# A change to a kernel

A Trainium2 kernel in Tile. Each change is traced through the code before it is run; then its result is given, and at the end why.

## The inputs

From the reference program:

~~~python
D_MODEL = 1024
BATCH = 1
SEQ = 256
DEPTH = 4
N_MIXERS = 3
HD = 64
H_MIX = 12
H_MEM = 4
MIX_W = H_MIX * HD
MEM_W = H_MEM * HD
N_MEM = 256
D_FF = 2816
ROPE_THETA = 10000.0
EPS = 1e-6
NEG = -1e30
FORCE = 1e9
RET_H = 6
RET_DK = 64
RET_DV = 128
RET_CHUNK = 128
DSA_H = 12
IDX_H = 8
IDX_D = 64
DSA_TOPK_MAX = 256
Q_BLK = 128
NSA_H = 12
NSA_G = 4
CMP_L = 32
CMP_S = 16
SLC_L = 64
SLC_N_MAX = 16
WIN = 512
SLC_Q_BLK = 16
N_A = (DEPTH + 2) // 3
N_B = (DEPTH + 1) // 3
N_C = DEPTH // 3
RET_SIZES = [RET_H * RET_DK, RET_H * RET_DK, RET_H * RET_DV, RET_H * RET_DV, MEM_W]
DSA_SIZES = [DSA_H * HD, HD, HD, IDX_H * IDX_D, IDX_D, IDX_H, MEM_W]
NSA_SIZES = [NSA_H * HD] + [NSA_G * HD] * 6 + [NSA_H * 3, MEM_W]
RET_COLS = sum(RET_SIZES)
DSA_COLS = sum(DSA_SIZES)
NSA_COLS = sum(NSA_SIZES)
kernel_name = 'hybrid_interleaved_retention_dsa_nsa_macaron'
_drawn_inputs = setup_inputs
def setup_inputs(seed: int = 0) -> dict:
    key = jax.random.key(seed)
    ks = jax.random.split(key, 24)
    f32 = jnp.float32
    def nrm(k, shape, fan_in):
        return jax.random.normal(k, shape, f32) * (fan_in ** -0.5)
    def gain(k, shape):
        return 1.0 + 0.05 * jax.random.normal(k, shape, f32)
    return {
        'x': jax.random.normal(ks[0], (BATCH, SEQ, D_MODEL), f32),
        'mem': jax.random.normal(ks[1], (BATCH, N_MEM, D_MODEL), f32),
        'ffn_norm': gain(ks[2], (DEPTH, 2, D_MODEL)),
        'ffn_w_gate': nrm(ks[3], (DEPTH, 2, D_MODEL, D_FF), D_MODEL),
        'ffn_w_up': nrm(ks[4], (DEPTH, 2, D_MODEL, D_FF), D_MODEL),
        'ffn_w_down': nrm(ks[5], (DEPTH, 2, D_FF, D_MODEL), D_FF),
        'mix_norm': gain(ks[6], (DEPTH, D_MODEL)),
        'w_out': nrm(ks[7], (DEPTH, MIX_W + MEM_W, D_MODEL), MIX_W + MEM_W),
        'mem_norm': gain(ks[8], (DEPTH, D_MODEL)),
        'mem_w_kv': nrm(ks[9], (DEPTH, D_MODEL, 2 * MEM_W), D_MODEL),
        'mem_qn': gain(ks[10], (DEPTH, HD)),
        'mem_kn': gain(ks[11], (DEPTH, HD)),
        'ret_w_in': nrm(ks[12], (N_A, D_MODEL, RET_COLS), D_MODEL),
        'dsa_w_in': nrm(ks[13], (N_B, D_MODEL, DSA_COLS), D_MODEL),
        'dsa_qn': gain(ks[14], (N_B, HD)),
        'dsa_kn': gain(ks[15], (N_B, HD)),
        'nsa_w_in': nrm(ks[16], (N_C, D_MODEL, NSA_COLS), D_MODEL),
        'nsa_qn': gain(ks[17], (N_C, HD)),
        'nsa_kn': gain(ks[18], (N_C, 3, HD)),
        'nsa_cmp_pos_k': 0.1 * jax.random.normal(ks[19], (N_C, CMP_L, HD), f32),
        'nsa_cmp_pos_v': 0.1 * jax.random.normal(ks[20], (N_C, CMP_L, HD), f32),
        'nsa_cmp_wk': nrm(ks[21], (N_C, CMP_L, HD, HD), CMP_L * HD),
        'nsa_cmp_wv': nrm(ks[22], (N_C, CMP_L, HD, HD), CMP_L * HD),
    }
def setup_inputs(seed=0):
    import zlib
    import numpy as np
    out = dict(_drawn_inputs(seed))
    spreads = {}
    factors = {'mem_norm': 4.438,
     'mem_qn': 5.937,
     'mem_kn': 6.04,
     'dsa_qn': 5.957,
     'dsa_kn': 6.41,
     'nsa_qn': 6.382,
     'nsa_kn': 6.835,
     'nsa_cmp_pos_k': 5.347}
    for name, (base, spread) in spreads.items():
        noise = np.random.default_rng([zlib.crc32(name.encode()), seed]).standard_normal(out[name].shape)
        drawn = base * np.exp(spread * noise) if base else spread * noise
        out[name] = __import__('jax').numpy.asarray(drawn.astype(out[name].dtype))
    for name, factor in factors.items():
        out[name] = (out[name] * factor).astype(out[name].dtype)
    return out
~~~

## The kernel

This version passes the check below. Parts that the changes do not touch are left out, as marked.

~~~python
from contextlib import ExitStack
import numpy as np
import concourse.bass as bass
import concourse.tile as tile
from concourse import mybir
F32 = mybir.dt.float32
F32R = mybir.dt.float32r
BF = mybir.dt.bfloat16
AF = mybir.ActivationFunctionType
OP = mybir.AluOpType
AX = mybir.AxisListType
PSUM = bass.MemoryType.PSUM
DEPTH = 4
NEG = -1.0e30
GONE = -3.0e38
EPS = 1e-6
FFN_ORDER = [("g", 0), ("g", 1), ("g", 2), ("g", 3), ("d", 0), ("g", 4), ("g", 5), ("d", 1),
             ("g", 6), ("g", 7), ("d", 2), ("g", 8), ("g", 9), ("d", 3), ("g", 10), ("d", 5), ("d", 4)]
C_CS, C_TRI, C_GI, C_DK, C_CM, C_ANY, C_CCS, C_BM = 0, 256, 384, 390, 396, 524, 525, 653
C_N = 657
B_ID, B_NEG, B_TRI, B_CMP = 0, 128, 256, 512
B_N = 542
def constants():
    f = np.zeros((128, C_N), np.float32)
    inv = np.float32(10000.0) ** (-np.arange(32, dtype=np.float32) / np.float32(32))
    def cs(pos):
        ang = (pos.astype(np.float32)[:, None] * inv[None, :]).astype(np.float64)
        c, s = np.cos(ang), np.sin(ang)
        return np.concatenate([c, c, -s, s], axis=1)
# ... lines 30 to 33 left out
    f[:60, C_BM:C_BM + 4] = np.tile(np.arange(4), 15)[:, None] == np.arange(4)
# ... lines 35 to 43 left out
    b[:, B_TRI + 128:B_TRI + 256] = p[None, :] > p[:, None]
    for t in range(2):
        b[:, B_CMP + 15 * t:B_CMP + 15 * t + 15] = (31 + 16 * np.arange(15))[None, :] > (p + 128 * t)[:, None]
    return f, b.astype(mybir.dt.np(BF))
HALVES = 9
WAIT = {"rq": 2, "rk": 3, "mq": 1, "dq": 1, "ik": 3, "dk": 4, "iq": 1, "nk": 3, "h": 2, "mkv": 4, "m0": 2, "m1": 1,
        "z": 1, "ck": 3, "cv": 4, "g": 1}
FLIP, BACK = (9, 9, 9), 8
RATE = [1, 1]
BOTH = 0
JRATE = 2
CMPAT, MEMAT = (0, 1), (1.5, 1.5)
KEYS = ((0, 2), (1, 3))
TURNS = [(1.7, [6, 7]), (2.8, [0, 1, 2]), (9, [3, 4, 5])]
WARM = 9
A1, A2, A4 = 12, 13, 9
BANKS = {"A": ("A", 4), "B": ("B", 2), "C": ("C", 2)}
CHUNK_DECAY = [float(np.exp(128 * np.log(1.0 - 2.0 ** (-5.0 - h)))) for h in range(6)]
class Net:
    def __init__(self, ctx, tc, a, layers):
        self.tc, self.nc, self.a = tc, tc.nc, a
        self.layers = layers
        def pool(name, **k):
            return ctx.enter_context(tc.tile_pool(name=name, bufs=1, **k))
        self.cp, self.wp, self.ap, self.sp = pool("const"), pool("weights"), pool("act"), pool("small")
        self.ps = pool("psum", space=PSUM)
        self.units, self.raw, self.parts = [], {}, {}
        self.n_fetch = self.n_split = 0
        self.seq, self.due, self.queue, self.rate, self.memkv = [], [], [[], []], [1, 1], {}
        self.ticks = 0
        self.joint, self.open = [], []
        self.st, self.splits = [{}, {}], []
        self.plan()
    def t4(self, shape, name, dt=F32):
        return self.ap.tile(shape, dt, name=name, tag="a4", bufs=A4)
    def t2(self, shape, name, dt=F32):
        return self.ap.tile(shape, dt, name=name, tag="a2", bufs=A2)
    def t1(self, shape, name, dt=F32):
        return self.ap.tile(shape, dt, name=name, tag="a1", bufs=A1)
    def ts(self, n, name):
        if n <= 16:
            return self.sp.tile([128, n], F32, name=name, tag="s16", bufs=40)
        return self.sp.tile([128, n], F32, name=name, tag="s60", bufs=5)
    def bank(self, name, kind):
        tag, bufs = BANKS[kind]
        return self.ps.tile([128, 512], F32, name=name, tag=tag, bufs=bufs)
    def pA(self, name):
        return [self.bank(f"{name}{b}", "A") for b in range(2)]
    def pB(self, name):
        return self.bank(name, "B")
    def pC(self, name):
        return self.bank(name, "C").rearrange("p (a b) -> p a b", a=4)
    def plan(self):
        a = self.a
        def ffn(i, j):
            for kind, u in FFN_ORDER:
                if kind == "g":
                    self.units.append(("w", [a["gu"][i, j, u, 0], a["gu"][i, j, u, 1]], None))
                elif u < 5:
                    self.units.append(("w", [a["dn"][i, j, 2 * u], a["dn"][i, j, 2 * u + 1]], None))
                else:
                    self.units.append(("w", [a["dn"][i, j, 10]], None))
        def memory(i):
            self.units.append(("w", [a["memT"]], None))
            self.units.append(("w", [a["mkv"][i, 0], a["mkv"][i, 1]], i))
            self.seq.append((len(self.units) - 2, 2))
        def both(n, first=0):
            self.seq += [(n, first), (n, 1 - first)]
# ... lines 112 to 138 left out
    def fetch(self):
# ... lines 140 to 144 left out
        for ap in self.units[u][1]:
            n = ap.shape[1]
            r = self.wp.tile([128, n], F32, name="raw", tag="raw", bufs=3)
# ... lines 148 to 153 left out
    def split(self):
# ... lines 155 to 160 left out
        def quarter(b, r, q):
            n = r.shape[1]
            hi = self.wp.tile([128, n // 2], F32R, name="hi", tag="hi", bufs=HALVES)
            lo = self.wp.tile([128, n // 2], F32R, name="lo", tag="lo", bufs=HALVES)
# ... lines 165 to 176 left out
        for b, r in enumerate(self.raw.pop(u)):
            for q in range(2):
                self.splits.append((u, lambda b=b, r=r, q=q: quarter(b, r, q)))
    def split_some(self, n, upto=-1):
        while self.splits and (n > 0 or self.splits[0][0] <= upto):
            self.splits.pop(0)[1]()
            n -= 1
    def advance(self):
        self.fetch()
        self.split()
    def mm3(self, out, ah, al, bh, bl, start, stop):
        mm = self.nc.tensor.matmul
        mm(out, ah, bh, start=start, stop=False)
        mm(out, ah, bl, start=False, stop=False)
        mm(out, al, bh, start=False, stop=stop)
    def project(self, out, s, u, order=range(8)):
        pr = self.parts[u]
        n = pr[0][0].shape[1] // 2
        order = list(order)
        for i, k in enumerate(order):
            wh, wl = pr[k // 2]
            c = slice(k % 2 * n, k % 2 * n + n)
            self.mm3(out[:, :n], s[0][:, k], s[1][:, k], wh[:, c], wl[:, c], i == 0, i == len(order) - 1)
            if i == 3:
                self.tick()
        return n
    def tick(self):
        due, self.due = self.due, []
        for n, fn in due:
            if n <= 1:
                fn()
            else:
                self.due.append((n - 1, fn))
        self.split_some(1 if len(self.splits) < 9 else 2)
        self.ticks += 1
        for t, q in enumerate(self.queue):
            n = self.rate[t]
            for _ in range(int(self.ticks * n) - int((self.ticks - 1) * n)):
                if q:
                    q.pop(0)()
        for _ in range(int(self.ticks * JRATE) - int((self.ticks - 1) * JRATE)):
            self.step()
    def push(self, key, t, first, second=None):
        i = len(self.joint)
        while i and self.joint[i - 1][0] > key:
            i -= 1
        self.joint.insert(i, (key, t, first, second))
    def step(self):
        if self.joint and len(self.open) < 2:
            key, t, first, second = self.joint[0]
            if second is None and any(o[0] == t for o in self.open):
                self.open.pop(0)[1]()
                return
            self.joint.pop(0)
            first()
            if second is not None:
                self.open.append((t, second))
        elif self.open:
            self.open.pop(0)[1]()
    def later(self, n, fn):
        todo = [fn]
        def once():
            while todo:
                todo.pop()()
        self.due.append((n, once))
        return once
    def flush(self, t):
        due, self.due = self.due, []
        for _, fn in due:
            fn()
        while any(o[0] == t for o in self.open) or any(j[1] == t for j in self.joint):
            self.step()
        while self.queue[t]:
            self.queue[t].pop(0)()
            if BOTH and self.queue[1 - t]:
                self.queue[1 - t].pop(0)()
        self.rate[t] = 1
    def rsqrt(self, ss, n, mul, add, name, rows=128):
        nc = self.nc
        m = self.ts(n, name + "_m")
        nc.gpsimd.tensor_scalar(m[:rows], ss, mul, add, op0=OP.mult, op1=OP.add)
        r = self.ts(n, name)
        nc.gpsimd.tensor_tensor(r[:rows], m[:rows], self.neghalf[:rows, :n], op=OP.pow)
        return r
    def norm_half(self, t, g, b, st):
        nc = self.nc
        if b == 0:
            st["s"] = (self.ap.tile([128, 8, 128], F32R, name=f"sh{t}", bufs=1),
                       self.ap.tile([128, 8, 128], F32R, name=f"sl{t}", bufs=1))
# ... lines 266 to 276 left out
    def norm_stats(self, t, st):
        nc = self.nc
        scr = self.t4([128, 1024], "scr")
        ss = self.ts(1, "ss")
        nc.scalar.activation(scr, self.X[t], AF.Square, accum_out=ss)
        r = self.rsqrt(ss, 1, 1.0 / 1024, EPS, "rstd")
        rh = self.ts(1, "rh")
        nc.gpsimd.tensor_scalar(rh, r, 0.5, None, op0=OP.mult)
        r2 = self.ts(1, "r2")
        nc.gpsimd.tensor_tensor(r2, r, r, op=OP.mult)
        st["n"] = (st["s"], r, rh, r2)
    def rope(self, dst, src, cs, heads, name, dup=0):
        nc = self.nc
        c, s = cs
# ... lines 291 to 299 left out
        return a, b
    def head_sq(self, src, heads, scale, name):
        nc = self.nc
        n = heads * 64
        sq = (self.t2 if n > 256 else self.t1)([128, heads, 64], name + "_sq")
        nc.scalar.activation(sq.rearrange("p h d -> p (h d)"), src, AF.Square, scale=scale)
        ss = self.ts(heads, name + "_ss")
        nc.vector.tensor_reduce(ss, sq, axis=AX.X, op=OP.add)
        return ss
    def turn(self, dst, srcs, eng, rows=128):
        nc = self.nc
        p = self.pC("pT")
        for k, s in enumerate(srcs):
            nc.tensor.transpose(p[:, k, :rows], s, self.ident[:rows, :rows])
        if eng == "act":
            nc.scalar.activation(dst, p[:, :len(srcs), :rows], AF.Copy)
        else:
            nc.vector.tensor_copy(dst, p[:, :len(srcs), :rows])
    def group(self, nk, heads, mask, scale, values, out, name):
        nc = self.nc
        nh = len(heads)
        m = nh // 2
        nch = nk // 128
        k = {}
        def weights():
            S = k["S"] = self.pA(name + "_s")
            Sv = [x[:, :m * nk].rearrange("p (m k) -> p m k", k=nk) for x in S]
            for b in range(2):
                if mask is not None:
                    n = mask.shape[1]
                    nc.tensor.matmul(Sv[b][:, :, nk - n:], self.cb[:, B_NEG:B_NEG + 128],
                                     mask[:, None, :].to_broadcast([128, m, n]), start=True, stop=True)
                for h in range(b, nh, 2):
                    nc.tensor.matmul(Sv[b][:, h // 2], heads[h][0](), heads[h][1], start=mask is None, stop=True,
                                     skip_group_check=mask is not None)
            mx = self.ts(nh, "mx")
            nb = self.ts(nh, "nb")
            swap = lambda x: x.rearrange("p (m b) -> p b m", b=2)
            P = k["P"] = self.t4([128, nh, nk], name + "_p")
            for b in range(2):
                nc.vector.tensor_reduce(swap(mx)[:, b], Sv[b], axis=AX.X, op=OP.max)
                nc.vector.scalar_tensor_tensor(swap(nb)[:, b], swap(mx)[:, b], -1.0, swap(scale)[:, b],
                                               op0=OP.mult, op1=OP.mult)
                for h in range(b, nh, 2):
                    nc.scalar.activation(P[:, h], Sv[b][:, h // 2], AF.Exp, bias=nb[:, h:h + 1],
                                         scale=scale[:, h:h + 1])
        def products():
            P = k["P"]
            items = [(h, c) for b in range(2) for h in range(b, nh, 2) for c in range(nch)]
            O = k["S"][0][:, :nh * 65].rearrange("p (h d) -> p h d", d=65)
            for g in range(0, len(items), 4):
                it = items[g:g + 4]
                PT = self.t2([128, 4, 128], name + "_pt")
                self.turn(PT[:, :len(it)], [P[:, h, c * 128:(c + 1) * 128] for h, c in it],
                          "act" if (g // 4) % 2 else "dve")
                for j, (h, c) in enumerate(it):
                    nc.tensor.matmul(O[:, h], PT[:, j], values(c, h), start=c == 0, stop=c == nch - 1)
            den = self.ts(nh, "den")
            nc.vector.reciprocal(den, O[:, :, 64])
            out(O, den)
        return weights, products
    def push_groups(self, t, groups):
        q = self.queue[t]
        for i, (w, p) in enumerate(groups):
            q.append(w)
            if i:
                q.append(groups[i - 1][1])
        q.append(groups[-1][1])
    def y_turn(self, t, ops, y, ks):
        nc = self.nc
        if not ops:
            ops["s"] = (self.ap.tile([128, 8, 128], F32R, name=f"sh{t}", bufs=1),
                        self.ap.tile([128, 8, 128], F32R, name=f"sl{t}", bufs=1))
        st = ops["s"]
        p = self.pC("pT")
        for i, k in enumerate(ks):
            nc.tensor.transpose(p[:, i], y[:, k * 128:(k + 1) * 128], self.ident)
        i = 0
        while i < len(ks):
            j = i + 1
            while j < len(ks) and ks[j] == ks[j - 1] + 1:
                j += 1
            d = slice(ks[i], ks[i] + j - i)
            nc.scalar.activation(st[0][:, d], p[:, i:j], AF.Copy)
            nc.vector.tensor_sub(st[1][:, d], p[:, i:j], st[0][:, d].bitcast(F32))
            i = j
    def mem_chain(self):
        for i in self.layers:
            um = yield
            self.mem_kv(i, um, um + 1)
    def mem_kv(self, i, um, uw):
        nc = self.nc
        mh, ml = zip(*self.parts[um])
        kT = self.t2([128, 2, 256], "mkT")
        V = self.t2([128, 2, 4, 65], "mV")
        self.memkv[i] = kT, V
        nc.gpsimd.memset(V[:, :, :, 64:65], 1.0)
        class Stationary:
            def __init__(self, tiles, c):
                self.t, self.c = [x.rearrange("p (k m) -> p k m", k=4) for x in tiles], c
            def __getitem__(self, key):
                return self.t[key[1] // 4][:, key[1] % 4, self.c]
        for m in range(2):
            p = self.pB("pmkv")
# ... lines 404 to 413 left out
            nc.vector.tensor_reduce(ss, sq, axis=AX.X, op=OP.add)
            rk = self.rsqrt(ss, 4, 1.0 / 64, EPS, "mrk")
            k1 = self.t1([128, 4, 64], "mk1")
            nc.gpsimd.tensor_tensor(k1, k0, rk[:, :, None].to_broadcast([128, 4, 64]), op=OP.mult)
            def turn(k1=k1, c=c):
                pt = self.pC("pT")
                for j in range(2):
                    nc.tensor.transpose(pt[:, j], k1[:, 2 * j:2 * j + 2].rearrange("p h d -> p (h d)"), self.ident)
                nc.scalar.activation(kT[:, :, c], pt[:, :2], AF.Copy, scale=self.mqk[:, i:i + 1])
            self.later(WAIT["mkv"], turn)
            self.tick()
    def mem_query(self, t, i, src, r, y):
        nc = self.nc
        q = self.t1([128, 256], "mq")
        nc.scalar.activation(q, src, AF.Copy, scale=r)
        ss = self.head_sq(src, 4, r, "mq")
        sc = self.rsqrt(ss, 4, 1.0, 64 * EPS, "msc")
        qT = self.t1([128, 2, 128], "mqT")
        ready = self.later(WAIT["mq"], lambda: self.turn(qT, [q[:, :128], q[:, 128:]], "dve"))
        kT, V = self.memkv[i]
        e = lambda h: slice(h % 2 * 64, h % 2 * 64 + 64)
        def query(h):
            ready()
            return qT[e(h), h // 2]
        heads = [(lambda h=h: query(h), kT[e(h), h // 2]) for h in range(4)]
        def out(O, den):
            nc.vector.tensor_mul(y[:, 768:].rearrange("p (h d) -> p h d", d=64), O[:, :, :64],
                                 den[:, :, None].to_broadcast([128, 4, 64]))
        return self.group(256, heads, None, sc, lambda c, h: V[:, c, h], out, "mem")
    def retention(self, t, ops, i, nrm):
        nc, L = self.nc, self.L
        s, r, rh, r2 = nrm
        y = self.t4([128, 1024], f"y{t}")
        cst = self.cf
        que = self.queue[t]
        f = self.ts(6, "rf")
        nc.gpsimd.tensor_scalar(f, cst[:, C_GI:C_GI + 6], r, None, op0=OP.mult)
        f2 = self.ts(6, "rf2")
        nc.gpsimd.tensor_tensor(f2, f, f, op=OP.mult)
        fh = self.ts(6, "rfh")
        nc.gpsimd.tensor_scalar(fh, f, rh, None, op0=OP.mult)
        dk = self.ts(6, "rdk")
        nc.gpsimd.tensor_scalar(dk, cst[:, C_DK:C_DK + 6], r2, None, op0=OP.mult)
        cs = self.cs(t)
        flat = lambda x: x.rearrange("p h d -> p (h d)")
        u = yield
        p = self.pB("p0")
# ... lines 461 to 463 left out
        nc.vector.tensor_add(q, a, b)
        k = self.t2([128, 6, 64], "rk")
        a, b = self.rope(None, p[:, 384:], cs, 2, "rrk")
        nc.gpsimd.tensor_tensor(k[:, :2], a, b, op=OP.add)
        qT = self.t2([128, 3, 128], "rqT")
        self.later(WAIT["rq"], lambda: self.turn(qT, [flat(q[:, 2 * j:2 * j + 2]) for j in range(3)], "act"))
        u = yield
        p = self.pB("p1")
        self.project(p, s, u)
        mem = self.mem_query(t, i, p[:, 256:], r, y)
        a, b = self.rope(None, p[:, :256], cs, 4, "rrk2")
        nc.gpsimd.tensor_tensor(k[:, 2:], a, b, op=OP.add)
        kd = self.t2([128, 6, 64], "rkd")
        nc.gpsimd.tensor_tensor(kd, k, dk[:, :, None].to_broadcast([128, 6, 64]), op=OP.mult)
        kT = self.t2([128, 3, 128], "rkT")
        self.later(WAIT["rk"], lambda: self.turn(kT, [flat(kd[:, 2 * j:2 * j + 2]) for j in range(3)], "act"))
        A = self.t4([128, 2, 3, 128], "rA")
        def inner():
            S = self.pA("rs")
            for b in range(2):
                for h in range(b, 6, 2):
                    e = slice(h % 2 * 64, h % 2 * 64 + 64)
                    nc.tensor.matmul(S[b][:, h // 2 * 128:h // 2 * 128 + 128], kT[e, h // 2], qT[e, h // 2],
                                     start=True, stop=True)
                nc.vector.tensor_mul(A[:, b], S[b][:, :384].rearrange("p (m k) -> p m k", k=128),
                                     cst[:, None, C_TRI:C_TRI + 128].to_broadcast([128, 3, 128]))
        que += [lambda: None] * WAIT["m0"] + [mem[0], inner, mem[1]]
        u = yield
        p = self.pB("p2")
        self.project(p, s, u)
        v = self.t4([128, 768], "rv")
        nc.scalar.activation(v[:, :512], p, AF.Copy)
        u = yield
        p = self.pB("p3")
        self.project(p, s, u)
        nc.scalar.activation(v[:, 512:], p[:, :256], AF.Copy)
        sg = self.t4([128, 768], "rsg")
        th = self.t2([128, 512], "rth")
        nc.scalar.activation(th[:, :256], p[:, 256:], AF.Tanh, scale=rh)
        nc.vector.scalar_tensor_tensor(sg[:, :256], th[:, :256], 1.0, p[:, 256:], op0=OP.add, op1=OP.mult)
        on = self.t4([128, 6, 128], "ron")
        onf = flat(on)
        def outer():
            O = self.pA("ro")
            Ov = lambda h: O[h % 2][:, h // 2 * 128:h // 2 * 128 + 128]
            for h in range(6):
                if t:
                    e = slice(h % 2 * 64, h % 2 * 64 + 64)
                    nc.tensor.matmul(Ov(h), qT[e, h // 2], L["state"][e, h // 2], start=True, stop=False)
                nc.tensor.matmul(Ov(h), A[:, h % 2, h // 2], v[:, h * 128:(h + 1) * 128], start=not t, stop=True)
            if not t:
                state = L["state"] = self.t2([128, 3, 128], "state")
                for j in range(3):
                    pz = self.pC("pT").rearrange("p a b -> p (a b)")
                    nc.tensor.matmul(pz[:, :256], flat(kd[:, 2 * j:2 * j + 2]), v[:, j * 256:j * 256 + 256],
                                     start=True, stop=True)
                    for e in range(2):
# ... lines 521 to 532 left out
            rs = self.rsqrt(va, 6, 1.0, EPS, "rrs")
            sc = self.ts(6, "rsc")
            nc.gpsimd.tensor_tensor(sc, rs, fh, op=OP.mult)
            bi = self.ts(6, "rbi")
            nc.vector.scalar_tensor_tensor(bi, mvv[:, :, 0], -1.0, sc, op0=OP.mult, op1=OP.mult)
            for h in range(6):
                nc.scalar.activation(on[:, h], Ov(h), AF.Identity, bias=bi[:, h:h + 1], scale=sc[:, h:h + 1])
        que.append(outer)
        que.append(lambda: nc.vector.tensor_mul(y[:, :256], onf[:, :256], sg[:, :256]))
        u = yield
        p = self.pB("p4")
        self.project(p, s, u)
        nc.scalar.activation(th, p, AF.Tanh, scale=rh)
        nc.vector.scalar_tensor_tensor(sg[:, 256:], th, 1.0, p, op0=OP.add, op1=OP.mult)
        def last():
            nc.vector.tensor_mul(y[:, 256:768], onf[:, 256:], sg[:, 256:])
            self.y_turn(t, ops, y, [2, 3, 4, 5])
        que += [lambda: self.y_turn(t, ops, y, [6, 7, 0, 1]), last]
    def queries(self, t, p, r, cs, sc, z, qT):
        nc = self.nc
        ss = self.head_sq(p[:, :384], 6, r, "dq")
        rq = self.rsqrt(ss, 6, 1.0, 64 * EPS, "dq")
        nc.gpsimd.tensor_scalar(sc[:, 6 * z:6 * z + 6], rq, r, None, op0=OP.mult)
        q = self.t2([128, 6, 64], "dq")
        a, b = self.rope(None, p[:, :384], cs, 6, "dq")
        nc.vector.tensor_add(q, a, b)
        qt = self.t2([128, 3, 128], "dqT")
        flat = lambda x: x.rearrange("p h d -> p (h d)")
        qT.append((qt, self.later(WAIT["dq"], lambda: self.turn(qt, [flat(q[:, 2 * j:2 * j + 2]) for j in range(3)],
                                                                "act"))))
    def query(self, qT, h):
        qt, ready = qT[h // 6]
        ready()
        return qt[h % 2 * 64:h % 2 * 64 + 64, h % 6 // 2]
    def dsa(self, t, ops, i, nrm):
        nc, L = self.nc, self.L
        s, r, rh, r2 = nrm
        que = self.queue[t]
        nk = 128 * (t + 1)
        y = self.t4([128, 1024], f"y{t}")
        flat = lambda x: x.rearrange("p h d -> p (h d)")
        if t == 0:
            L["ikT"] = self.t1([128, 256], "ikT")
            L["kT"] = self.t1([128, 256], "kT")
            L["v"] = self.t1([128, 2, 65], "dv")
            nc.gpsimd.memset(L["v"][:, :, 64:65], 1.0)
        u = yield
        p = self.pB("p0")
        self.project(p, s, u)
        ab = lambda x: x.to_broadcast([128, 2, 64])
        a, b = self.rope(None, p[:, 0:64], self.cs(t), 1, "ik")
        ik0 = self.t1([128, 1, 64], "ik0")
# ... lines 585 to 587 left out
        ss = self.head_sq(p[:, 64:128], 1, r, "dk")
        rk = self.rsqrt(ss, 1, 1.0 / 64, EPS, "drk")
        rr = self.ts(1, "drr")
        nc.gpsimd.tensor_tensor(rr, rk, r, op=OP.mult)
        a, b = self.rope(None, p[:, 64:128], L["kcs"][t], 1, "dk")
        k0 = self.t1([128, 1, 64], "k0")
# ... lines 594 to 597 left out
        iw = self.ts(8, "iw")
        nc.vector.tensor_copy(iw, p[:, 192:200])
        mem = self.mem_query(t, i, p[:, 200:456], r, y)
        c = slice(t * 128, t * 128 + 128)
        self.later(WAIT["ik"], lambda: self.turn(L["ikT"][:, None, c], [flat(ik)], "dve"))
        self.later(WAIT["dk"], lambda: self.turn(L["kT"][:, None, c], [flat(k)], "dve"))
        que += [lambda: None] * WAIT["m0"] + [mem[0]] + [lambda: None] * WAIT["m1"] + [mem[1]]
        u = yield
        p = self.pB("p1")
        self.project(p, s, u)
        iq = self.t2([128, 8, 64], "iq")
        a, b = self.rope(None, p, self.cs(t), 8, "iq")
        nc.vector.tensor_add(iq, a, b)
        iqT = self.t2([128, 4, 128], "iqT")
        self.later(WAIT["iq"], lambda: self.turn(iqT, [flat(iq[:, 2 * j:2 * j + 2]) for j in range(4)], "act"))
        acc = self.t1([128, 256], "score")
        if t:
            nc.gpsimd.memset(acc[:, :128], 0.0)
        nc.gpsimd.tensor_copy(acc[:, nk - 128:nk], self.cf[:, C_CM:C_CM + 128])
        unsel = self.t1([128, 256], "unsel", BF)
        def score(h0):
            S = self.pA("is")
            Sv = [x[:, :2 * nk].rearrange("p (m k) -> p m k", k=nk) for x in S]
            rel = self.t4([128, 2, 2, nk], "rel")
            for b in range(2):
                for h in range(h0 + b, h0 + 4, 2):
                    e = slice(h % 2 * 64, h % 2 * 64 + 64)
                    nc.tensor.matmul(Sv[b][:, (h - h0) // 2], iqT[e, h // 2], L["ikT"][e, :nk],
                                     start=True, stop=True)
                nc.scalar.activation(rel[:, b], Sv[b], AF.Relu)
            for h in range(h0, h0 + 4):
                nc.vector.scalar_tensor_tensor(acc[:, :nk], rel[:, h % 2, (h - h0) // 2], iw[:, h:h + 1],
                                               acc[:, :nk], op0=OP.mult, op1=OP.add)
        def select():
            for _ in range(8):
                m8 = self.ts(8, "m8")
                nc.vector.max(m8, acc[:, :nk])
                nc.vector.match_replace(acc[:, :nk], in_to_replace=m8, in_values=acc[:, :nk], imm_value=GONE)
            nc.vector.scalar_tensor_tensor(unsel[:, :nk], acc[:, :nk], GONE,
                                           self.cb[:, B_TRI + 256 - nk:B_TRI + 256],
                                           op0=OP.not_equal, op1=OP.max)
        que += [lambda: score(0), lambda: score(4), select]
        mask = unsel[:, :nk]
        sc = self.ts(12, "dsc")
        qT = []
        for z in range(2):
            u = yield
            p = self.pB("p2")
            self.project(p, s, u)
            self.queries(t, p, r, L["qcs"][t], sc, z, qT)
        steps = [[0, 1, 2, 3], [4, 5, 6, 7], [8, 9, 10, 11]] if t else [list(range(6)), list(range(6, 12))]
        groups = []
        e = lambda h: slice(h % 2 * 64, h % 2 * 64 + 64)
        for hs in steps:
            heads = [(lambda h=h: self.query(qT, h), L["kT"][e(h), :nk]) for h in hs]
            def out(O, den, hs=hs):
                nc.vector.tensor_mul(
                    y[:, hs[0] * 64:hs[-1] * 64 + 64].rearrange("p (h d) -> p h d", d=64), O[:, :, :64],
                    den[:, :, None].to_broadcast([128, len(hs), 64]))
                self.y_turn(t, ops, y, list(range(hs[0] // 2, hs[-1] // 2 + 1)))
            groups.append(self.group(nk, heads, mask, sc[:, hs[0]:hs[-1] + 1], lambda c, h: L["v"][:, c], out, "dsa"))
        que.append(lambda: self.y_turn(t, ops, y, [6, 7]))
        self.push_groups(t, groups)
    def nsa(self, t, ops, i, nrm):
        nc, L = self.nc, self.L
        s, r, rh, r2 = nrm
        que = self.queue[t]
        nk = 128 * (t + 1)
        nb = 15 if t else 7
        nr = 4 * nb
        y = self.t4([128, 1024], f"y{t}")
        flat = lambda x: x.rearrange("p h d -> p (h d)")
        cst = self.cf
        u = yield
        if t == 0:
            L["z"] = [self.t4([128, 16, 15, 4], f"z{c}") for c in "kv"]
            L["cw"] = self.wp.tile([128, 2048], F32, name="raw", tag="raw", bufs=3)
# ... lines 675 to 679 left out
        for c in range(2):
            nc.scalar.activation(kc[:, c], p[:, 256 * c:256 * c + 256].rearrange("p (g o d) -> p g o d", g=4, o=1)
                                 .to_broadcast([128, 4, 2, 64]), AF.Copy, scale=r)
        if t == 0:
            L["ckT"] = self.ts(60, "ckT")
            L["bd"] = self.t1([128, 4, 64], "bd")
        ckT, bd = L["ckT"], L["bd"]
        W = {}
        def blocks(c):
# ... lines 689 to 691 left out
            for l2 in range(2):
                e = slice(64 * l2, 64 * l2 + 64)
                for half in range(2):
                    m0 = 1 if (half and not t) else 0
                    m1 = 7 if (t and not half) else 8
                    n0 = m0 + 8 * t - half
                    n = m1 - m0
                    src = pt[e].rearrange("p g (m l o) -> p l m g o", l=8, o=2)[:, :, m0:m1, :, l2]
                    pos = self.cpos[c][e, 8 * half:8 * half + 8]
# ... lines 701 to 703 left out
        def conv(c, kv):
            pc = self.pC("pT").rearrange("p a b -> p (a b)")
            for lp in range(16):
                nc.tensor.matmul(pc[:60, :64], L["z"][c][:, lp].rearrange("p n g -> p (n g)"), cw[:, c, lp],
                                 start=lp == 0, stop=lp == 15)
            nc.scalar.activation(kv, pc[:60, :64], AF.Copy)
# ... lines 710 to 724 left out
        def compress_v():
            vv = self.t1([128, 64], "cv")[:60]
            conv(1, vv)
            nc.vector.tensor_mul(bd[:60], vv[:, None, :].to_broadcast([60, 4, 64]),
                                 cst[:60, C_BM:C_BM + 4, None].to_broadcast([60, 4, 64]))
            self.turn(ckT[:, None, :60], [W["kk"]], "dve", rows=60)
# ... lines 731 to 744 left out
        rk = self.rsqrt(ss, 8, 1.0 / 64, EPS, "nrk")
        rr = self.ts(8, "nrr")
        nc.gpsimd.tensor_scalar(rr, rk, r, None, op0=OP.mult)
# ... lines 748 to 761 left out
        sc = self.ts(12, "nsc")
        qT = []
        Q = lambda h: self.query(qT, h)
        mask = self.cb[:, B_TRI + 128:B_TRI + 256]
        state = {"seen": set()}
        def add(O, w, h0, n):
            i = h0
            while i < h0 + n:
# ... lines 770 to 782 left out
                i = j
        def attention(*parts):
            heads, cols = [], []
            for b_, h0, n in parts:
                for h in range(h0, h0 + n):
                    heads.append((lambda h=h: Q(h), L["kT"][h % 2 * 64:h % 2 * 64 + 64, 2 * b_ + h % 4 // 2, :nk]))
                    cols.append((b_, h % 4))
            if len(parts) == 1:
                scl = sc[:, parts[0][1]:parts[0][1] + parts[0][2]]
            else:
                scl = self.ts(len(heads), "nsc2")
                n = 0
                for b_, h0, m in parts:
                    nc.gpsimd.tensor_copy(scl[:, n:n + m], sc[:, h0:h0 + m])
                    n += m
            def out(O, den):
                w = self.ts(len(heads), "gw")
                n = 0
                for b_, h0, m in parts:
                    g0 = 12 * (1 + b_) + h0
                    nc.vector.tensor_mul(w[:, n:n + m], den[:, n:n + m], gt[:, g0:g0 + m])
                    add(O[:, n:n + m, :64], w[:, n:n + m], h0, m)
                    n += m
            return self.group(nk, heads, mask, scl, lambda c, h: L["v"][cols[h][0]][:, c, cols[h][1]], out, "nsa")
        def cmp_products():
            P, S, den = W["P"], W["S"], W["den"]
            PT = self.t2([128, 3, 128], "cpt")
# ... lines 810 to 816 left out
            for h0, n in ((0, 6), (6, 2), (8, 4)):
                O = S[h0 // 8][:, h0 % 8 * 64:(h0 % 8 + n) * 64].rearrange("p (h d) -> p h d", d=64)
                add(O, den[:, h0:h0 + n], h0, n)
        def cmp_weights():
            S = W["S"] = self.pA("cs")
# ... lines 822 to 834 left out
            D = self.t1([128, 3, nb, 4], "cd")
            for b in range(2):
                for g in range(2):
                    nc.vector.tensor_sub(D[:, :, :, 2 * g + b],
                                         Sv[b].rearrange("p (r g) n -> p g r n", g=2)[:, g],
                                         mx.rearrange("p (r g) -> p g r", g=4)[:, 2 * g + b, :, None]
                                         .to_broadcast([128, 3, nb]))
            nc.gpsimd.tensor_tensor(D, D, sc.rearrange("p (r o g) -> p r o g", r=3, o=1)
                                    .to_broadcast([128, 3, nb, 4]), op=OP.mult)
            P = W["P"] = self.t1([128, 3, nb, 4], "cp")
            nc.scalar.activation(P.rearrange("p r n g -> p (r n g)"), D.rearrange("p r n g -> p (r n g)"), AF.Exp)
            den = W["den"] = self.ts(12, "cden")
            nc.vector.tensor_reduce(den.rearrange("p (r g) -> p r g", g=4), P.rearrange("p r n g -> p r g n"),
                                    axis=AX.X, op=OP.add)
            nc.vector.reciprocal(den, den)
            nc.vector.tensor_mul(den, den, gt[:, :12])
        for z in range(2):
            u = yield
            p = self.pB("p1")
            self.project(p, s, u)
            if not z:
                gt = self.ts(36, "gt")
                nc.scalar.activation(gt, p[:, 384:420], AF.Tanh, scale=rh)
                nc.gpsimd.tensor_scalar(gt, gt, 0.5, 0.5, op0=OP.mult, op1=OP.add)
                if not t:
                    nc.gpsimd.tensor_scalar(gt[:, :12], gt[:, :12], cst[:, C_ANY:C_ANY + 1], None, op0=OP.mult)
            self.queries(t, p, r, L["qcs"][t], sc, z, qT)
            h = 6 * z
            if t:
                gs = [attention((0, h, 4)), attention((1, h, 4)), attention((0, h + 4, 2), (1, h + 4, 2))]
            else:
                gs = [attention((0, h, 6)), attention((1, h, 6))]
            if z:
                gs.insert(CMPAT[t], (cmp_weights, cmp_products))
            def push(z=z, gs=gs):
                for x, g in enumerate(gs):
                    self.push((KEYS[t][z], x), t, *g)
            self.later(WAIT["g"], push)
        self.rate[t] = RATE[t]
        u = yield
        p = self.pB("p0")
        self.project(p, s, u)
        mem = self.mem_query(t, i, p[:, :256], r, y)
        self.push((KEYS[t][1], MEMAT[t]), t, *mem)
        for x, ks in TURNS:
            self.push((KEYS[t][1], x), t, lambda ks=ks: self.y_turn(t, ops, y, ks))
    def cs(self, t):
        c = self.cf[:, C_CS + 128 * t:C_CS + 128 * (t + 1)]
        return c[:, :64], c[:, 64:]
    def layer_consts(self, i):
        nc = self.nc
        kind = i % 3
        self.L = {}
        if kind == 0:
            return
        n = 2 if kind == 1 else 4
        ga = self.t4([128, n, 2, 64], "ga")
        nc.gpsimd.dma_start(ga.rearrange("p a b d -> p (a b d)"), self.a["dgain" if kind == 1 else "ngain"])
        m = 3 if kind == 2 else 2
        tab = self.ap.tile([128, 3, 2, 2, 64], F32, name="tab", bufs=1)
        def table(dst, g, base, rows):
            b = base.rearrange("p (c d) -> p c d", c=2)
            nc.gpsimd.tensor_tensor(dst, b, ga[:rows, g], op=OP.mult)
# ... lines 898 to 902 left out
        if kind == 1:
            self.L["kcs"] = pick(1)
        else:
            self.L["kcs"] = [pick(1), pick(2)]
            ct = self.L["ccs"] = self.t1([128, 2, 64], "ct")
            table(ct[:60], 3, self.cf[:60, C_CCS:C_CCS + 128], 60)
            self.cpos = []
            for c in range(2):
                q = self.ts(16, f"cpos{c}")
                nc.gpsimd.dma_start(q, self.a["cpos"][c])
                self.cpos.append(q)
    def ffn(self, t, g, st):
        nc = self.nc
        H, acc, nd = {}, None, 0
        X = self.X[t]
        for kind, ui in FFN_ORDER:
# ... lines 919 to 921 left out
            if kind == "g":
# ... lines 923 to 929 left out
                hl = H[ui] = self.t2([128, 2, 2, 128], "hT", F32R)
                def turn(h=h, hl=hl):
                    c = self.pC("pT")
                    for k in range(2):
                        nc.tensor.transpose(c[:, k], h[:, k * 128:k * 128 + 128], self.ident)
                    nc.scalar.activation(hl[:, 0], c[:, :2], AF.Copy)
                    nc.vector.tensor_sub(hl[:, 1], c[:, :2], hl[:, 0].bitcast(F32))
# ... lines 937 to 961 left out
    def chain(self, t):
        nc = self.nc
        X = self.X[t]
# ... lines 965 to 989 left out
    def run(self):
        nc, a = self.nc, self.a
        cp = self.cp
        self.X = [cp.tile([128, 1024], F32, name=f"x{t}") for t in range(2)]
        self.cf = cp.tile([128, C_N], F32, name="cf")
        self.cb = cp.tile([128, B_N], BF, name="cb")
        self.ident = cp.tile([128, 128], F32, name="ident")
        self.gains = cp.tile([128, 16, 8], F32, name="gains")
        self.neghalf = cp.tile([128, 12], F32, name="neghalf")
# ... lines 999 to 1001 left out
        warm = cp.tile([128, 512], BF, name="warm")
# ... lines 1003 to 1005 left out
        for _ in range(WARM):
# ... lines 1007 to 1021 left out
        mq = cp.tile([128, 2, 4], F32, name="mqk")
        nc.gpsimd.dma_start(mq.rearrange("p a b -> p (a b)"), a["mqk"])
        late = []
        def memory():
            self.mqk = cp.tile([128, 4], F32, name="mqkp")
            nc.gpsimd.tensor_tensor(self.mqk, mq[:, 0], mq[:, 1], op=OP.mult)
            self.rmem = []
            for m in range(2):
# ... lines 1030 to 1035 left out
                r = cp.tile([128, 1], F32, name=f"rmem{m}")
# ... lines 1037 to 1052 left out
def units_of(w, cols):
    lead = w.shape[:-2]
    n = w.shape[-1] // cols
    z = w.reshape(lead + (2, 4, 128, n, cols))
    m = len(lead)
    z = z.transpose(tuple(range(m)) + (m + 3, m, m + 2, m + 1, m + 4))
    return z.reshape(lead + (n, 2, 128, 4 * cols))
# ... lines 1060 to 1063 left out
    mem = g("mem").reshape(256, 1024)
# ... lines 1065 to 1086 left out
    q, kc, vc, ks, vs, kw, vw, ga, qm = np.split(w, np.cumsum([768] + [256] * 6 + [36])[:8], axis=1)
# ... lines 1088 to 1102 left out
    def gain_rows(rows):
        r = np.concatenate([np.concatenate([x, x[32:], x[:32]]) for x in rows])
        return np.broadcast_to(r[None], (128, r.shape[0]))
    out["dgain"] = gain_rows([g("dsa_qn")[0], g("dsa_kn")[0]])
    nk = g("nsa_kn")[0]
# ... lines 1108 to 1115 left out
def build(nc, arrays, layers=range(DEPTH)):
    a = {n: nc.dram_tensor(n, v.shape, mybir.dt.from_np(v.dtype), kind="ExternalInput").ap()
         for n, v in arrays.items()}
    a["out"] = nc.dram_tensor("out", (256, 1024), F32, kind="ExternalOutput").ap()
    with tile.TileContext(nc) as tc:
        with ExitStack() as ctx:
            Net(ctx, tc, a, list(layers)).run()
def kernel(**inputs):
    import concourse.bacc as bacc
    from concourse.bass_utils import run_bass_kernel_spmd
    arrays = layout(inputs)
    nc = bacc.Bacc("TRN2", target_bir_lowering=False, num_devices=1)
    build(nc, arrays)
    r = run_bass_kernel_spmd(nc, [arrays], core_ids=[0])
    return r.results[0]["out"].reshape(1, 256, 1024)
~~~

## The check

Each version is built for the chip and then run in the instruction-level simulator with its race detector on. The run must end, and the outputs must be finite and agree with the reference within bounds. A version can fail by a data race, a semaphore race, a deadlock, NaN or inf, wrong values, a read of memory that it has not written, or a refusal by the build. The simulator fills memory that was never written with NaN and refuses most reads of bytes that still belong to an earlier tile. Tile gives a tile its slot at its first write; tiles of one tag take their slots in the order in which the code first writes them, while other ready work may be reordered; a deadlock over slots is found when the kernel is built.

## Change 1, to the kernel above

~~~diff
--- before.py
+++ after.py
@@ -47,10 +47,10 @@
     return f, b.astype(mybir.dt.np(BF))
 HALVES = 9
 WAIT = {"rq": 2, "rk": 3, "mq": 1, "dq": 1, "ik": 3, "dk": 4, "iq": 1, "nk": 3, "h": 2, "mkv": 4, "m0": 2, "m1": 1,
-        "z": 1, "ck": 3, "cv": 4, "g": 1}
+        "z": 1, "ck": 3, "cv": 4, "g": 1, "dg": 1}
 FLIP, BACK = (9, 9, 9), 8
-RATE = [1, 1]
-BOTH = 0
+R_MEM, R_IN, R_OUT, R_Y = (0, 2), (1, 3), (4, 5), (6, 7)
+D_MEM, D_SC, D_G = (0, 1), (2, 3), ((4, 5), (6, 7))
 JRATE = 2
 CMPAT, MEMAT = (0, 1), (1.5, 1.5)
 KEYS = ((0, 2), (1, 3))
@@ -69,7 +69,7 @@
         self.ps = pool("psum", space=PSUM)
         self.units, self.raw, self.parts = [], {}, {}
         self.n_fetch = self.n_split = 0
-        self.seq, self.due, self.queue, self.rate, self.memkv = [], [], [[], []], [1, 1], {}
+        self.seq, self.due, self.memkv = [], [], {}
         self.ticks = 0
         self.joint, self.open = [], []
         self.st, self.splits = [{}, {}], []
@@ -209,11 +209,6 @@
                 self.due.append((n - 1, fn))
         self.split_some(1 if len(self.splits) < 9 else 2)
         self.ticks += 1
-        for t, q in enumerate(self.queue):
-            n = self.rate[t]
-            for _ in range(int(self.ticks * n) - int((self.ticks - 1) * n)):
-                if q:
-                    q.pop(0)()
         for _ in range(int(self.ticks * JRATE) - int((self.ticks - 1) * JRATE)):
             self.step()
     def push(self, key, t, first, second=None):
@@ -224,15 +219,15 @@
     def step(self):
         if self.joint and len(self.open) < 2:
             key, t, first, second = self.joint[0]
-            if second is None and any(o[0] == t for o in self.open):
-                self.open.pop(0)[1]()
+            if isinstance(second, tuple) and any(o[0] == t and o[1] <= second for o in self.open):
+                self.open.pop(0)[2]()
                 return
             self.joint.pop(0)
             first()
-            if second is not None:
-                self.open.append((t, second))
+            if callable(second):
+                self.open.append((t, key, second))
         elif self.open:
-            self.open.pop(0)[1]()
+            self.open.pop(0)[2]()
     def later(self, n, fn):
         todo = [fn]
         def once():
@@ -246,11 +241,6 @@
             fn()
         while any(o[0] == t for o in self.open) or any(j[1] == t for j in self.joint):
             self.step()
-        while self.queue[t]:
-            self.queue[t].pop(0)()
-            if BOTH and self.queue[1 - t]:
-                self.queue[1 - t].pop(0)()
-        self.rate[t] = 1
     def rsqrt(self, ss, n, mul, add, name, rows=128):
         nc = self.nc
         m = self.ts(n, name + "_m")
@@ -358,13 +348,6 @@
             nc.vector.reciprocal(den, O[:, :, 64])
             out(O, den)
         return weights, products
-    def push_groups(self, t, groups):
-        q = self.queue[t]
-        for i, (w, p) in enumerate(groups):
-            q.append(w)
-            if i:
-                q.append(groups[i - 1][1])
-        q.append(groups[-1][1])
     def y_turn(self, t, ops, y, ks):
         nc = self.nc
         if not ops:
@@ -445,7 +428,6 @@
         s, r, rh, r2 = nrm
         y = self.t4([128, 1024], f"y{t}")
         cst = self.cf
-        que = self.queue[t]
         f = self.ts(6, "rf")
         nc.gpsimd.tensor_scalar(f, cst[:, C_GI:C_GI + 6], r, None, op0=OP.mult)
         f2 = self.ts(6, "rf2")
@@ -487,7 +469,7 @@
                                      start=True, stop=True)
                 nc.vector.tensor_mul(A[:, b], S[b][:, :384].rearrange("p (m k) -> p m k", k=128),
                                      cst[:, None, C_TRI:C_TRI + 128].to_broadcast([128, 3, 128]))
-        que += [lambda: None] * WAIT["m0"] + [mem[0], inner, mem[1]]
+        self.later(WAIT["m0"], lambda: [self.push((R_MEM[t], 0), t, *mem), self.push((R_IN[t], 0), t, inner)])
         u = yield
         p = self.pB("p2")
         self.project(p, s, u)
@@ -537,8 +519,10 @@
             nc.vector.scalar_tensor_tensor(bi, mvv[:, :, 0], -1.0, sc, op0=OP.mult, op1=OP.mult)
             for h in range(6):
                 nc.scalar.activation(on[:, h], Ov(h), AF.Identity, bias=bi[:, h:h + 1], scale=sc[:, h:h + 1])
-        que.append(outer)
-        que.append(lambda: nc.vector.tensor_mul(y[:, :256], onf[:, :256], sg[:, :256]))
+        def mul():
+            nc.vector.tensor_mul(y[:, :256], onf[:, :256], sg[:, :256])
+        self.push((R_OUT[t], 0), t, outer)
+        self.push((R_OUT[t], 1), t, mul)
         u = yield
         p = self.pB("p4")
         self.project(p, s, u)
@@ -547,7 +531,8 @@
         def last():
             nc.vector.tensor_mul(y[:, 256:768], onf[:, 256:], sg[:, 256:])
             self.y_turn(t, ops, y, [2, 3, 4, 5])
-        que += [lambda: self.y_turn(t, ops, y, [6, 7, 0, 1]), last]
+        self.push((R_Y[t], 0), t, lambda: self.y_turn(t, ops, y, [6, 7, 0, 1]), (R_Y[t], 0))
+        self.push((R_Y[t], 1), t, last)
     def queries(self, t, p, r, cs, sc, z, qT):
         nc = self.nc
         ss = self.head_sq(p[:, :384], 6, r, "dq")
@@ -567,7 +552,6 @@
     def dsa(self, t, ops, i, nrm):
         nc, L = self.nc, self.L
         s, r, rh, r2 = nrm
-        que = self.queue[t]
         nk = 128 * (t + 1)
         y = self.t4([128, 1024], f"y{t}")
         flat = lambda x: x.rearrange("p h d -> p (h d)")
@@ -601,7 +585,7 @@
         c = slice(t * 128, t * 128 + 128)
         self.later(WAIT["ik"], lambda: self.turn(L["ikT"][:, None, c], [flat(ik)], "dve"))
         self.later(WAIT["dk"], lambda: self.turn(L["kT"][:, None, c], [flat(k)], "dve"))
-        que += [lambda: None] * WAIT["m0"] + [mem[0]] + [lambda: None] * WAIT["m1"] + [mem[1]]
+        self.later(WAIT["m0"], lambda: self.push((D_MEM[t], 0), t, *mem))
         u = yield
         p = self.pB("p1")
         self.project(p, s, u)
@@ -636,32 +620,39 @@
             nc.vector.scalar_tensor_tensor(unsel[:, :nk], acc[:, :nk], GONE,
                                            self.cb[:, B_TRI + 256 - nk:B_TRI + 256],
                                            op0=OP.not_equal, op1=OP.max)
-        que += [lambda: score(0), lambda: score(4), select]
+        for f in (lambda: score(0), lambda: score(4), select):
+            self.push((D_SC[t], 0), t, f)
         mask = unsel[:, :nk]
         sc = self.ts(12, "dsc")
         qT = []
+        e = lambda h: slice(h % 2 * 64, h % 2 * 64 + 64)
+        def attention(hs):
+            heads = [(lambda h=h: self.query(qT, h), L["kT"][e(h), :nk]) for h in hs]
+            def out(O, den):
+                nc.vector.tensor_mul(
+                    y[:, hs[0] * 64:hs[-1] * 64 + 64].rearrange("p (h d) -> p h d", d=64), O[:, :, :64],
+                    den[:, :, None].to_broadcast([128, len(hs), 64]))
+            return self.group(nk, heads, mask, sc[:, hs[0]:hs[-1] + 1], lambda c, h: L["v"][:, c], out, "dsa")
+        steps = [[[0, 1, 2, 3]], [[4, 5, 6, 7], [8, 9, 10, 11]]] if t else [[list(range(6))], [list(range(6, 12))]]
         for z in range(2):
             u = yield
             p = self.pB("p2")
             self.project(p, s, u)
             self.queries(t, p, r, L["qcs"][t], sc, z, qT)
-        steps = [[0, 1, 2, 3], [4, 5, 6, 7], [8, 9, 10, 11]] if t else [list(range(6)), list(range(6, 12))]
-        groups = []
-        e = lambda h: slice(h % 2 * 64, h % 2 * 64 + 64)
-        for hs in steps:
-            heads = [(lambda h=h: self.query(qT, h), L["kT"][e(h), :nk]) for h in hs]
-            def out(O, den, hs=hs):
-                nc.vector.tensor_mul(
-                    y[:, hs[0] * 64:hs[-1] * 64 + 64].rearrange("p (h d) -> p h d", d=64), O[:, :, :64],
-                    den[:, :, None].to_broadcast([128, len(hs), 64]))
-                self.y_turn(t, ops, y, list(range(hs[0] // 2, hs[-1] // 2 + 1)))
-            groups.append(self.group(nk, heads, mask, sc[:, hs[0]:hs[-1] + 1], lambda c, h: L["v"][:, c], out, "dsa"))
-        que.append(lambda: self.y_turn(t, ops, y, [6, 7]))
-        self.push_groups(t, groups)
+            def push(z=z):
+                for hs in steps[z]:
+                    self.push((D_G[t][z], hs[-1]), t, *attention(hs))
+            self.later(WAIT["dg"], push)
+        g = D_G[t]
+        if t:
+            turns = [(7, (g[0], 9), [6, 7, 0, 1]), (11, (g[1], 7), [2, 3]), (12, (g[1], 11), [4, 5])]
+        else:
+            turns = [(11, (g[0], 9), [6, 7, 0, 1]), (12, (g[1], 11), [2, 3, 4, 5])]
+        for x, k, ks in turns:
+            self.push((g[1], x), t, lambda ks=ks: self.y_turn(t, ops, y, ks), k)
     def nsa(self, t, ops, i, nrm):
         nc, L = self.nc, self.L
         s, r, rh, r2 = nrm
-        que = self.queue[t]
         nk = 128 * (t + 1)
         nb = 15 if t else 7
         nr = 4 * nb
@@ -870,14 +861,14 @@
                 for x, g in enumerate(gs):
                     self.push((KEYS[t][z], x), t, *g)
             self.later(WAIT["g"], push)
-        self.rate[t] = RATE[t]
         u = yield
         p = self.pB("p0")
         self.project(p, s, u)
         mem = self.mem_query(t, i, p[:, :256], r, y)
         self.push((KEYS[t][1], MEMAT[t]), t, *mem)
         for x, ks in TURNS:
-            self.push((KEYS[t][1], x), t, lambda ks=ks: self.y_turn(t, ops, y, ks))
+            k = (KEYS[t][1], x)
+            self.push(k, t, lambda ks=ks: self.y_turn(t, ops, y, ks), k)
     def cs(self, t):
         c = self.cf[:, C_CS + 128 * t:C_CS + 128 * (t + 1)]
         return c[:, :64], c[:, 64:]
~~~

### Trace

1. The diff, in its order.
   - Constants: `WAIT` gains `"dg": 1`. `RATE` and `BOTH` go, and the key tables `R_MEM, R_IN, R_OUT, R_Y`, `D_MEM, D_SC, D_G` arrive.
   - `__init__`, `tick`, `flush`: `self.queue` and `self.rate` are removed. `joint` and `open` remain.
   - `step`: entries of `open` become `(t, key, second)`. A tuple as `second` is now a barrier key.
   - `push_groups` is removed.
   - `retention`: mem, `inner`, `outer`, `mul`, `y_turn` and `last` go through `push`. They touch tag A banks, `kT`/`qT` (tag a2), and `A`, `on`, `sg`, `y` (tag a4).
   - `dsa`: mem, scores, groups and `y_turn` go through `push`.
   - `nsa`: the rate line goes, and each `TURNS` entry passes its own key as barrier.

2. Names. `que`, `self.queue` and `self.rate` have no remaining printed reader. `chain` and `run` are partly left out, so a use there cannot be excluded. The key tables are pairs indexed by `t` in {0, 1}, and `D_G[t]` is `(4, 5)` or `(6, 7)`. All keys compare as tuples of numbers.

3. `step`. `push` defaults `second` to None. A callable is opened, while a tuple is neither opened nor called. `isinstance(second, tuple) and any(...)` pops `self.open.pop(0)[2]()`, which matches the new triple. Each such pop shortens `open`, so the barrier cannot loop for ever. In `flush`, `o[0]` and `j[1]` are still `t`. This hunk is consistent.

4. Banks of tag A. Can two open groups and a third item starve? `first()` runs only with `len(self.open) < 2`, so at most one open group holds 2 of 4 banks. A one-part item such as `inner` takes the other 2 and its `tensor_mul` readers release them in the same call. Opening a second group fills 4, and the next step then pops the oldest. No starvation follows from these printed lines. Accumulators in `ffn` are left out.

5. `dsa` ordering. After unit 0 of t=0 at tick n, `later(3)` for ikT is set. Assuming the tiles alternate, t=1 unit 0 ticks before t=0 unit 1, after which the scores are pushed and `iq` gets `later(1)`. In each tick the due list runs first, so both the `ikT` turn and the `iqT` turn precede `score(0)`. The mem push at n+2 needs only its own qT, whose accessor calls `ready()`. The head queries of the groups also use `ready`, and `dk` with 4 ticks lands before the groups of `z=0`, pushed after a later projection. These reads are covered under that alternation.

6. `dsa` turns of y. For t=0 the turn with x=11 waits for open keys up to `(4, 9)`, which includes mem `(0, 0)` and group `(4, 5)`. It reads columns 768 on and 0 to 255, written by mem and group 0. The x=12 turn waits for up to `(5, 11)`. The groups of `z=1` enter at the next tick's due processing, before that tick's steps, so neither turn overtakes them. For t=1 the keys `(6, 9)`, `(7, 7)`, `(7, 11)` cover groups 3, 7 and 11 likewise.

7. `retention`, timing of `inner`. The old line was `[lambda: None] * WAIT["m0"] + [mem[0], inner, mem[1]]`, drained one entry per tick. Call the tick inside unit 1's projection T. The old trips were T+1 and T+2 empty, T+3 `mem[0]`, T+4 `inner`. The writer of `kT` is `self.later(WAIT["rk"], lambda: self.turn(kT, ...))` with `rk` = 3. `tick` turns (3) into 2 at T+1, into 1 at T+2, and runs it at T+3. In the old code `kT` was therefore written one tick before `inner`.

8. The same timing in the new code. `self.later(WAIT["m0"], ...)` has n = 2: it becomes 1 at T+1 and fires at T+2. There it pushes `((0, 0), 0, mem[0], mem[1])` and `((1, 0), 0, inner)`. After the due loop the same tick runs `int(ticks * 2) - int((ticks - 1) * 2)` = 2 steps. Could other entries use those steps up? In layer 0, the first to run, nothing printed has pushed into `joint` before, and `open` is empty. The t=1 mem has key 2, and its own `later(2)` is set after t=0's.

9. Those two steps.
   - Step one: `joint[0]` is mem, `weights()` runs, and `open` holds one entry.
   - Step two: `joint[0]` is `inner` with `second` None, the barrier test is false, and `first()` runs `inner`.
   - `inner` issues `nc.tensor.matmul(S[b][...], kT[e, h // 2], qT[e, h // 2], ...)`. For h = 0 that is `kT[0:64, 0]`.
   - At this moment the `rk` entry sits in `self.due` with n = 1. Its `turn`, the only printed write to `kT`, is emitted at T+3.

10. Does anything close this? `inner` calls no `ready()`, unlike `query` in `mem_query`, and the return value of the `rk` `later` is discarded. Extra ticks from `mem_kv` or the other tile lower both counts together, so the gap 3 against 2 always leaves one tick. Both entries are set after the same projection. `qT` is safe: `rq` = 2 was set a whole unit earlier. Tile orders accesses by the order in which the code makes them, so a later write cannot feed this earlier read. `kT` is a fresh `t2` tile with no write at all before the matmul.

11. The t=1 trip. Its push fires two ticks later under alternation. The two steps go to mem of t=1, then to `inner` of t=1. `inner` of t=1 then runs before its own turn too. t=0 is hit, which is enough.

12. Rest of `retention`. `outer` of t=0 (key 4) sorts after `inner` (1) and before `outer` of t=1 (5). `y_turn` with barrier `(6, 0)` closes an open mem `(0, 0)` before reading columns 768 on. `last` reads columns 256 to 767 only, written just before. Pressure on tag a4 changes with the new order, but the total depends on lines left out.

13. Weighing. The certain fault is `inner` of t=0 reading `kT` before its first write, in layer 0 and independent of engine timing. The bytes are unwritten or belong to another tile of tag a2. A slot deadlock is possible but not shown by printed lines, and NaN downstream would come only after this read. The forecast is a refused read of unwritten memory.

Verdict before the run: it reads memory that it has not written, or goes out of bounds (chance of passing: 4 in 100).

### Result

The version read memory that it had not written, or went out of bounds.

~~~text
RuntimeError: Attempt to read data for sbuf tensor rkT_1997 (id: 375) accessed memory that's potentially conflicting with
  - rrq_a_1865 (line 80, 
~~~

## Trying a fix

Steps 9 and 10 found it. `rkT_1997` is `kT` of `retention`; `rrq_a_1865`, named with line 80 before the message is cut, is the slot's earlier tile. `inner` must call the `rk` entry before reading, whatever its tick. `score` relies on tick distance for `ikT`, so it gets the same guard.

~~~diff
--- before.py
+++ after.py
@@ -459,7 +459,8 @@
         nc.gpsimd.tensor_tensor(kd, k, dk[:, :, None].to_broadcast([128, 6, 64]), op=OP.mult)
         kT = self.t2([128, 3, 128], "rkT")
-        self.later(WAIT["rk"], lambda: self.turn(kT, [flat(kd[:, 2 * j:2 * j + 2]) for j in range(3)], "act"))
+        ready = self.later(WAIT["rk"], lambda: self.turn(kT, [flat(kd[:, 2 * j:2 * j + 2]) for j in range(3)], "act"))
         A = self.t4([128, 2, 3, 128], "rA")
         def inner():
+            ready()
             S = self.pA("rs")
             for b in range(2):
@@ -584,5 +585,5 @@
         mem = self.mem_query(t, i, p[:, 200:456], r, y)
         c = slice(t * 128, t * 128 + 128)
-        self.later(WAIT["ik"], lambda: self.turn(L["ikT"][:, None, c], [flat(ik)], "dve"))
+        ready = self.later(WAIT["ik"], lambda: self.turn(L["ikT"][:, None, c], [flat(ik)], "dve"))
         self.later(WAIT["dk"], lambda: self.turn(L["kT"][:, None, c], [flat(k)], "dve"))
         self.later(WAIT["m0"], lambda: self.push((D_MEM[t], 0), t, *mem))
@@ -601,4 +602,5 @@
         unsel = self.t1([128, 256], "unsel", BF)
         def score(h0):
+            ready()
             S = self.pA("is")
             Sv = [x[:, :2 * nk].rearrange("p (m k) -> p m k", k=nk) for x in S]
~~~

`ready()` emits the pending turn before `inner` reads `kT`, and `once` makes the later due entry empty, so the transposes are written once. The turn takes one tag C bank and releases it before the tag A banks are needed. The main risk is slot order in tags a4 and a2 under the new schedule: `y`, `A`, `v`, `sg` of both tiles and one `on` already make nine of `A4` = 9. The known read is closed, so a pass is likely. Chance of passing: 77 in 100.

The patched version passed the check.

The run confirms the cause and the patch as a whole, in the simulator (the patched version was not run on a chip). `ready()` in `inner` cures the fault: the write is emitted before its reader. It gives up one tick of spacing. The hunk in `score` was not tested alone and is not proven needed. Its `iqT`, the `qT` in `inner` and `L["kT"]` in the `dsa` groups still rest on tick counts.

## Why change 1 failed

The deciding rule: a tile must be written, in code order, before a matmul reads it. Before the change, two empty queue entries and `mem[0]` ahead of it, at one entry per tick, put `inner` one tick behind the write, with no call to enforce it. Nothing emitted makes the matmul wait for a copy that comes later in the code, so a chip would be harmed, multiplying stale bytes (not run).

The trace in hindsight. Steps 7 to 9 decided it: 3 ticks for the write against 2 for the push, and two steps inside T+2. The recount agrees.

Step 10's "always leaves one tick" does not consider `flush`: it empties `due` in one pass, `rk` before `m0`, and would leave a gap of 0 if it came while both are pending. The failure shows that no such flush saved this run. Its main point, that `inner` calls no `ready()`, stands.

Step 6 is false in "neither turn overtakes them": the x=11 turn of t=0 has key `(5, 11)`, the same as the group of `z=1`, and `push` inserts the later group behind it. That is harmless, since this turn reads only what mem and group 0 wrote. The patched version keeps this order and passed.

Step 5 is false in "needs only its own qT": the mem heads also read `kT` and `V` of `self.memkv[i]`, and `mem_kv` defers the turn into that `kT` by 4 ticks and discards the returned call. That order rests on tick counts and on left-out lines; the patched run shows no fault there.

Steps 5 and 11 assumed that the tiles alternate, which lies in left-out lines. That change 1 was built and reached the simulator already settles step 12's open doubt about tag a4 and step 4's about banks. No second fault showed.

To carry over. When work moves from a queue drained one entry per tick to a scheduler that runs several per tick, recount for each deferred write the tick of the write and the earliest tick of its reader, and look for a reader that does not call the write's `ready`.
